# Rescheduling the feed-forward tail: output norm and residual through free PSUM banks, earlier square sums, and reordered SP transfers and Pool staging

A Trainium2 kernel in raw Bass, reviewed for correctness before it was run.

## The reference

~~~python
import jax, jax.numpy as jnp
from jax import lax
import numpy as np
D_MODEL = 1024
BATCH = 1
SEQ = 1024
DEPTH = 1
DEC_BATCH = 8
DEC_SEQ = 1
PAST_LEN = 8192
PAGE_SIZE = 128
CONV_DIM = D_MODEL // 2
CONV_WIDTH = 31
RET_HEADS = 4
RET_QK_DIM = 128
RET_V_DIM = 256
RET_QK_WIDTH = RET_HEADS * RET_QK_DIM
RET_V_WIDTH = RET_HEADS * RET_V_DIM
RET_CHUNK = 128
FFN_DIM = 4 * D_MODEL
ROPE_BASE = 10000.0
EPS = 1e-6
IN_SIZES = (CONV_DIM, CONV_DIM, RET_QK_WIDTH, RET_QK_WIDTH, RET_V_WIDTH, RET_V_WIDTH, D_MODEL, D_MODEL)
IN_COLS = sum(IN_SIZES)
IN_SPLITS = [int(s) for s in np.cumsum(IN_SIZES)[:-1]]
kernel_name = "gated_conformer_retention_decoder_step"
def rms_norm(x, w):
    xf = x.astype(jnp.float32)
    y = xf * lax.rsqrt(jnp.mean(xf * xf, axis=-1, keepdims=True) + EPS)
    return (y * w.astype(jnp.float32)).astype(x.dtype)
def layer_norm(x, w, b):
    xf = x.astype(jnp.float32)
    mu = jnp.mean(xf, axis=-1, keepdims=True)
    xc = xf - mu
    y = xc * lax.rsqrt(jnp.mean(xc * xc, axis=-1, keepdims=True) + EPS)
    return (y * w.astype(jnp.float32) + b.astype(jnp.float32)).astype(x.dtype)
def rotary(x, pos):
    half = x.shape[-1] // 2
    freqs = 1.0 / (ROPE_BASE ** jnp.linspace(0.0, 1.0, half, dtype=jnp.float32))
    ang = pos[:, None] * freqs[None, :]
    c = jnp.cos(ang)[None, :, None, :]
    s = jnp.sin(ang)[None, :, None, :]
    x1, x2 = x[..., :half], x[..., half:]
    return jnp.concatenate([x1 * c - x2 * s, x2 * c + x1 * s], axis=-1)
def log_gammas():
    return jnp.log1p(-jnp.exp2(-5.0 - jnp.arange(RET_HEADS, dtype=jnp.float32)))
def retention_chunk(S, q, k, v):
    C = q.shape[1]
    lg = log_gammas()
    idx = jnp.arange(C, dtype=jnp.float32)
    diff = idx[:, None] - idx[None, :]
    causal = diff >= 0
    expo = jnp.where(causal, diff, 0.0)
    decay = jnp.where(causal[None], jnp.exp(expo[None] * lg[:, None, None]), 0.0)
    scores = jnp.einsum('bihd,bjhd->bhij', q, k) * decay[None]
    intra = jnp.einsum('bhij,bjhe->bihe', scores, v)
    q_decay = jnp.exp((idx + 1.0)[:, None] * lg[None, :])
    cross = jnp.einsum('bihd,bhde->bihe', q, S) * q_decay[None, :, :, None]
    k_decay = jnp.exp((C - 1.0 - idx)[:, None] * lg[None, :])
    S_new = jnp.exp(C * lg)[None, :, None, None] * S + jnp.einsum(
        'bjhd,bjhe->bhde', k * k_decay[None, :, :, None], v)
    return S_new, intra + cross
def retention_scan(q, k, v, S0):
    B, T = q.shape[0], q.shape[1]
    chunk = RET_CHUNK if T % RET_CHUNK == 0 else T
    n = T // chunk
    def to_chunks(a):
        return jnp.moveaxis(a.reshape(B, n, chunk, a.shape[2], a.shape[3]), 1, 0)
    def step(S, qkv):
        qc, kc, vc = qkv
        return retention_chunk(S, qc, kc, vc)
    S_fin, o = lax.scan(step, S0, (to_chunks(q), to_chunks(k), to_chunks(v)))
    o = jnp.moveaxis(o, 0, 1).reshape(B, T, RET_HEADS, RET_V_DIM)
    return S_fin, o
def mixer(xn, conv_buf, ret_state, pos, w_in, w_dw, b_dw, conv_ln_w, conv_ln_b,
          w_conv_out, w_ret_out, w_o):
    B, T, _ = xn.shape
    proj = xn @ w_in
    a_val, a_gate, q, k, v, g, gate_a, gate_b = jnp.split(proj, IN_SPLITS, axis=-1)
    u = a_val * jax.nn.sigmoid(a_gate)
    full = jnp.concatenate([conv_buf.astype(u.dtype), u], axis=1)
    conv = lax.conv_general_dilated(
        full, w_dw[:, None, :], window_strides=(1,), padding='VALID',
        dimension_numbers=('NWC', 'WIO', 'NWC'), feature_group_count=CONV_DIM) + b_dw
    new_buf = full[:, full.shape[1] - (CONV_WIDTH - 1):]
    a_out = jax.nn.silu(layer_norm(conv, conv_ln_w, conv_ln_b)) @ w_conv_out
    qf = rotary(q.reshape(B, T, RET_HEADS, RET_QK_DIM).astype(jnp.float32), pos)
    kf = rotary(k.reshape(B, T, RET_HEADS, RET_QK_DIM).astype(jnp.float32), pos) * (RET_QK_DIM ** -0.5)
    vf = v.reshape(B, T, RET_HEADS, RET_V_DIM).astype(jnp.float32)
    S_new, o = retention_scan(qf, kf, vf, ret_state.astype(jnp.float32))
    o = o * lax.rsqrt(jnp.mean(o * o, axis=-1, keepdims=True) + EPS)
    o = o.reshape(B, T, RET_V_WIDTH).astype(xn.dtype)
    b_out = (jax.nn.silu(g) * o) @ w_ret_out
    merged = jax.nn.sigmoid(gate_a) * a_out + jax.nn.sigmoid(gate_b) * b_out
    return merged @ w_o, new_buf, S_new
def block(x, conv_buf, ret_state, pos, p):
    (n_mix_pre, n_mix_post, w_in, w_dw, b_dw, conv_ln_w, conv_ln_b, w_conv_out,
     w_ret_out, w_o, n_ffn_pre, n_ffn_post, w_up, w_down) = p
    m, new_buf, S_new = mixer(rms_norm(x, n_mix_pre), conv_buf, ret_state, pos, w_in, w_dw, b_dw,
                              conv_ln_w, conv_ln_b, w_conv_out, w_ret_out, w_o)
    h = x + rms_norm(m, n_mix_post)
    f = jnp.square(jax.nn.relu(rms_norm(h, n_ffn_pre) @ w_up)) @ w_down
    return h + rms_norm(f, n_ffn_post), new_buf, S_new
def setup_inputs(seed: int = 0) -> dict:
    key = jax.random.key(seed)
    ks = jax.random.split(key, 20)
    f32 = jnp.float32
    def nrm(k, shape, scale):
        return jax.random.normal(k, shape, f32) * scale
    def gain(k, n):
        return 1.0 + nrm(k, (DEPTH, n), 0.02)
    return {
        "x_prompt": nrm(ks[0], (BATCH, SEQ, D_MODEL), 1.0),
        "x_sample": nrm(ks[1], (DEC_BATCH, DEC_SEQ, D_MODEL), 1.0),
        "cache_conv": nrm(ks[2], (DEPTH, DEC_BATCH, CONV_WIDTH - 1, CONV_DIM), 0.5),
        "state_ret": nrm(ks[3], (DEPTH, DEC_BATCH, RET_HEADS, RET_QK_DIM, RET_V_DIM), 0.5),
        "norm_mix_pre": gain(ks[4], D_MODEL),
        "norm_mix_post": gain(ks[5], D_MODEL),
        "w_in": nrm(ks[6], (DEPTH, D_MODEL, IN_COLS), D_MODEL ** -0.5),
        "w_dw": nrm(ks[7], (DEPTH, CONV_WIDTH, CONV_DIM), CONV_WIDTH ** -0.5),
        "b_dw": nrm(ks[8], (DEPTH, CONV_DIM), 0.01),
        "conv_ln_w": gain(ks[9], CONV_DIM),
        "conv_ln_b": nrm(ks[10], (DEPTH, CONV_DIM), 0.01),
        "w_conv_out": nrm(ks[11], (DEPTH, CONV_DIM, D_MODEL), CONV_DIM ** -0.5),
        "w_ret_out": nrm(ks[12], (DEPTH, RET_V_WIDTH, D_MODEL), RET_V_WIDTH ** -0.5),
        "w_o": nrm(ks[13], (DEPTH, D_MODEL, D_MODEL), D_MODEL ** -0.5),
        "norm_ffn_pre": gain(ks[14], D_MODEL),
        "norm_ffn_post": gain(ks[15], D_MODEL),
        "w_ffn_up": nrm(ks[16], (DEPTH, D_MODEL, FFN_DIM), D_MODEL ** -0.5),
        "w_ffn_down": nrm(ks[17], (DEPTH, FFN_DIM, D_MODEL), FFN_DIM ** -0.5),
    }
def reference(x_prompt, x_sample, cache_conv, state_ret, norm_mix_pre, norm_mix_post, w_in,
              w_dw, b_dw, conv_ln_w, conv_ln_b, w_conv_out, w_ret_out, w_o, norm_ffn_pre,
              norm_ffn_post, w_ffn_up, w_ffn_down):
    B, T = x_prompt.shape[0], x_prompt.shape[1]
    Bs, Ts = x_sample.shape[0], x_sample.shape[1]
    pos_p = jnp.arange(T, dtype=jnp.float32)
    pos_s = PAST_LEN + jnp.arange(Ts, dtype=jnp.float32)
    zero_buf = jnp.zeros((B, CONV_WIDTH - 1, CONV_DIM), x_prompt.dtype)
    zero_S = jnp.zeros((B, RET_HEADS, RET_QK_DIM, RET_V_DIM), jnp.float32)
    xp, xs = x_prompt, x_sample
    conv_p, ret_p, conv_s, ret_s = [], [], [], []
    for l in range(DEPTH):
        p = (norm_mix_pre[l], norm_mix_post[l], w_in[l], w_dw[l], b_dw[l], conv_ln_w[l],
             conv_ln_b[l], w_conv_out[l], w_ret_out[l], w_o[l], norm_ffn_pre[l],
             norm_ffn_post[l], w_ffn_up[l], w_ffn_down[l])
        xp, cb, sp = block(xp, zero_buf, zero_S, pos_p, p)
        xs, cbs, ss = block(xs, cache_conv[l], state_ret[l], pos_s, p)
        conv_p.append(cb)
        ret_p.append(sp)
        conv_s.append(cbs)
        ret_s.append(ss)
    new_conv_prompt = jnp.stack(conv_p)
    new_ret_prompt = jnp.stack(ret_p)
    new_conv_sample = jnp.stack(conv_s)
    new_ret_sample = jnp.stack(ret_s)
    return (xp, xs, new_conv_prompt, new_ret_prompt, new_conv_sample, new_ret_sample)
_drawn_inputs = setup_inputs
def setup_inputs(seed=0):
    import zlib
    import numpy as np
    out = dict(_drawn_inputs(seed))
    spreads = {}
    factors = {'norm_mix_post': 3.626,
     'b_dw': 5.328,
     'conv_ln_w': 12.313,
     'conv_ln_b': 23.229,
     'norm_ffn_pre': 12.868,
     'norm_ffn_post': 17.837}
    for name, (base, spread) in spreads.items():
        noise = np.random.default_rng([zlib.crc32(name.encode()), seed]).standard_normal(out[name].shape)
        drawn = base * np.exp(spread * noise) if base else spread * noise
        out[name] = __import__('jax').numpy.asarray(drawn.astype(out[name].dtype))
    for name, factor in factors.items():
        out[name] = (out[name] * factor).astype(out[name].dtype)
    return out
~~~

## The kernel before

This version passed the check below.

Parts that the change does not touch are left out, as marked.

~~~python
from contextlib import ExitStack
import numpy as np
import concourse.bass as bass
from concourse import mybir
F32 = mybir.dt.float32
F32R = mybir.dt.float32r
ALU = mybir.AluOpType
ACT = mybir.ActivationFunctionType
P = 128
D_MODEL = 1024
SEQ = 1024
DEC = 8
T = SEQ + DEC
CHUNKS = 3
CH = T // CHUNKS
KT = D_MODEL // P
CONV_DIM = 512
CT = CONV_DIM // P
TAPS = 31
HIST = TAPS - 1
UW = HIST + T
HEADS = 4
PAIRS = HEADS // 2
DK = 128
DV = 256
RC = 128
NRC = SEQ // RC
FFN = 4096
EPS = 1e-6
PAST_LEN = 8192
ROPE_BASE = 10000.0
GAMMA = [1.0 - 2.0 ** (-5.0 - h) for h in range(HEADS)]
SLOT_TILES = 4
SLOT = SLOT_TILES * P
HT = T // 2
HC = HT // 2
QK = KT // 2
RING = 3
DIRECT = 2
UNITS = FFN // P // 2
GROUPS = UNITS // QK
UPV = UNITS - DIRECT
NV = UPV + UNITS
STEPS = 7
RAW = 4
HL = 2
V_PRE, V_POST, V_FPRE, V_FPOST, V_LNW, V_LNB, V_BDW, NVEC = 0, 8, 16, 24, 32, 36, 40, 44
G_XSTAT = 0
G_U, S_U = 1, 0
G_QKV, S_QKV = [9, 39], [16, 64]
G_G, S_G = [17, 47], [32, 80]
G_GA, S_GA = 21, 40
G_LNM, G_LNV = 25, 27
G_AOUT, S_AOUT = 31, 56
G_GB, S_GB = 51, 88
G_WO, S_WO = 67, 120
G_WOB, S_WOB = 71, 128
G_FFN, S_FFN = 77, 136
S_FAST = S_FFN + 4 * DIRECT
NSLOT = 264
def build(nc, xT, wseq, vecs, wdwT, cacheT, s_in, rope, mask_d, ident_d,
          yT, convp, convs, retp, rets):
    vscr = nc.dram_tensor("v_sample_scratch", (PAIRS, DEC, 2 * DV), F32, kind="Internal").ap()
    uscr = nc.dram_tensor("hidden_scratch", (GROUPS, STEPS, P, QK, HT), F32, kind="Internal").ap()
    hscr = nc.dram_tensor("h_scratch", (P, KT, T), F32, kind="Internal").ap()
    with ExitStack() as ctx:
# ... lines 67 to 73 left out
        def sem(name):
            return ctx.enter_context(nc.semaphore(name))
# ... lines 76 to 150 left out
        ps = ctx.enter_context(nc.psum_tensor("ps", [P, 8, 512], F32))
# ... lines 152 to 278 left out
        E_WOB = done(S_WOB - 1)
        E_FFN = E_WOB + 2 * CHUNKS + 2
        HALVES = (slice(0, HT), slice(HT, T))
        KHALVES = (slice(0, QK), slice(QK, KT))
        X_OF = ((0, 0, 0), (0, 1, 0), (1, 0, 1), (1, 1, 1), (1, 1, 0), (1, 0, 0), (0, 1, 1))
        BANKS = [(2, 0, 1)]
        while len(BANKS) < NV:
            a_, b_, c_ = BANKS[-1]
            BANKS.append((c_, a_, b_))
        def step_done(v, i):
            return 2 * (STEPS * v + i) + 2
        EV_UP_A = {"e1": 1, "e3": 2, "e4": 3, "e7": 4}
        EV_UP_D = {"e2": 1, "e5": 2, "e6a": 3, "e6b": 4}
        EV_DOWN = {"e1": 1, "e2": 2, "e3": 3, "e4": 4, "e5": 5, "e6a": 6, "e6b": 7, "e7": 8}
        def evicted(e, v, name):
            if v < UPV and name in EV_UP_A:
                e.wait_ge(ev_a, 4 * v + EV_UP_A[name])
            elif v < UPV:
                e.wait_ge(ev_d, 4 * v + EV_UP_D[name])
            else:
                e.wait_ge(ev_d, 4 * UPV + 8 * (v - UPV) + EV_DOWN[name])
        def pair(n):
            return ps[:, 2 * n:2 * n + 2, 0:HC]
        def two(ap):
            return ap.rearrange("p (s n) -> p s n", s=2)
        def raw_loads(v):
# ... lines 305 to 316 left out
        def hq_row(u, a):
            return hq_rows(u, a, a + 1).rearrange("p a n -> p (a n)")
        def stored(e, u):
            e.wait_ge(st_u[u % 2], 48 * (u // 2 + 1))
        def staged_h(n):
            b = n % 4
            return hq_g[:, 4 * b:4 * b + 4, :] if b < 2 else (stg_a, stg_b)[b - 2][:, 0:QK, HT:T]
        OP_SLOT = (0, 1, 3, 4, 5, 6, 2)
        DVE_LO, POOL_LO = (0, 2, 4, 5, 6), (1, 3)
        def lo_made(e, n):
# ... lines 327 to 329 left out
            else:
                e.wait_ge(c_lo, 2 * (len(DVE_LO) * g + DVE_LO.index(i)) + 2)
        def quad_lo(e, i, src, ks=slice(0, QK)):
            x, kh, th = X_OF[i]
            hi, lo = (t[:, KHALVES[kh], HALVES[th]][:, ks, :] for t in ((fx_h, fx_l), (tx_h, tx_l))[x])
            return e.tensor_tensor(lo, src[:, ks, :], hi.bitcast(F32), ALU.subtract)
        def taken(e, g, shift=0):
            e.wait_ge(ps_free[g % 2], shift + (g // 2 + 1))
        def free_set(pe, g, shift=0):
            if g >= 2:
                taken(pe, g - 2, shift)
        YD = 5
        RINGS = ((w_h[:, 0, :], w_l[:, 0, :]), (w_h[:, 1, :], w_l[:, 1, :]), (w2_h[:], w2_l[:]))
        DIRECT_W = RINGS + ((w3_h[:], w3_l[:]),)
        block = ctx.enter_context(nc.Block())
        @block.sync
        def _(sp):
            sp.dma_start(x_in[:, 0:4, 0:CH], xT[:, 0:4, 0:CH]).then_inc(x_ld[0], 16)
            sp.dma_start(x_in[:, :, CH:2 * CH], xT[:, :, CH:2 * CH]).then_inc(x_ld[1], 16)
            for s in range(RAW):
                sp.dma_start(raw[:, s, :], wseq[s]).then_inc(raw_ld[s], 16)
            sp.dma_start(x_in[:, :, 2 * CH:T], xT[:, :, 2 * CH:T]).then_inc(x_ld[2], 16)
            with sp.Fori(1, S_FAST // RAW + 1) as i:
                for s in range(RAW):
                    sp.wait_ge(w_split, i * RAW + (s - RAW + 1))
                    sp.dma_start(raw[:, s, :], wseq[bass.ds(i * RAW + s, 1)].rearrange("a p n -> (a p) n")
                                 ).then_inc(raw_ld[s], 16)
            sp.wait_ge(h_dve, CHUNKS)
            sp.wait_ge(h_pool, CHUNKS)
            sp.dma_start(hscr, h_res[:]).then_inc(h_sp, 16)
            def store_unit(u):
                g, j = divmod(u, QK)
                sp.wait_ge(t_u, 4 * u + 4)
                sp.dma_start(uscr[g, 0, :, j, :], hq_row(u, 0)).then_inc(st_u[u % 2], 16)
                sp.dma_start(uscr[g, 1:3, :, j, :].rearrange("s p n -> p s n"), hq_rows(u, 2, 4)
                             ).then_inc(st_u[u % 2], 16)
                sp.dma_start(uscr[g, 3:7, :, j, :].rearrange("s p n -> p s n"), hq_rows(u, 4, 8)
                             ).then_inc(st_u[u % 2], 16)
            def load_operand(n):
                g, i = divmod(n, STEPS)
                if n >= 4:
                    lo_made(sp, n - 4)
                sp.dma_start(staged_h(n), uscr[g, OP_SLOT[i]]).then_inc(stg_ld[n % 4], 16)
            store_unit(0)
            for v in range(NV):
                d = v - UPV
                p, g = d % 4, d // 4
                if v + 1 < NV:
                    n = S_FAST + 4 * (v + 1)
                    sp.wait_ge(s_op, 4 * v + 3)
                    sp.wait_ge(q_lo, STEPS * v + 1)
                    sp.dma_start(raw[:, 0, :], wseq[n]).then_inc(raw_ld[0], 16)
                    sp.wait_ge(s_op, 4 * v + 4)
                    sp.wait_ge(q_lo, STEPS * v + 2)
                    sp.dma_start(raw[:, 1, :], wseq[n + 1]).then_inc(raw_ld[1], 16)
                    sp.wait_ge(q_lo, STEPS * v + 4)
                    sp.dma_start(raw[:, 2, :], wseq[n + 2]).then_inc(raw_ld[2], 16)
                    sp.wait_ge(q_lo, STEPS * v + 5)
                    sp.dma_start(raw[:, 3, :], wseq[n + 3]).then_inc(raw_ld[3], 16)
                if v == UPV - 1:
                    stored(sp, UNITS - 3)
                    load_operand(0)
                    load_operand(1)
                    stored(sp, UNITS - 4)
                    load_operand(2)
                    load_operand(3)
                if d <= 0:
                    store_unit(v + 1)
                if d >= 0 and p == 1 and g + 1 < GROUPS:
                    stored(sp, UNITS - 2)
                    stored(sp, UNITS - 1)
                    for i in range(4):
                        load_operand(STEPS * (g + 1) + i)
                if v >= UPV - 1 and d % 4 == 3 and g + 1 < GROUPS:
                    for i in range(4, STEPS):
                        load_operand(STEPS * (g + 1) + i)
                if v == NV - 3:
                    lo_made(sp, STEPS * GROUPS - 1)
                    lo_made(sp, STEPS * (GROUPS - 1) + 3)
                    sp.dma_start(stg_a[:, 0:QK, HT:T], hscr[:, KHALVES[0], HALVES[0]]).then_inc(h_ld[0], 16)
                    sp.dma_start(stg_b[:, 0:QK, HT:T], hscr[:, KHALVES[1], HALVES[0]]).then_inc(h_ld[0], 16)
            sp.wait_ge(pm, step_done(NV - 1, 0))
            sp.dma_start(stg_a[:, 0:QK, 0:HT], hscr[:, KHALVES[0], HALVES[1]]).then_inc(h_ld[1], 16)
            sp.dma_start(stg_b[:, 0:QK, 0:HT], hscr[:, KHALVES[1], HALVES[1]]).then_inc(h_ld[1], 16)
            for t in range(2):
                sp.wait_ge(y_dve, t + 1)
                sp.dma_start(yT[:, 0:YD, HALVES[t]], fac[:, 0:YD, HALVES[t]]).then_inc(y_st, 16)
                sp.wait_ge(y_pool, t + 1)
                sp.dma_start(yT[:, YD:8, HALVES[t]], fac[:, YD:8, HALVES[t]]).then_inc(y_st, 16)
            sp.wait_ge(y_st, 16 * 4)
            sp.wait_ge(cv_out, 16 * 2)
            sp.wait_ge(rp_st, 16 * PAIRS)
            for s in range(2):
                sp.wait_ge(ss_st[s], 16 + 16 * (DEC // 2) * PAIRS)
            sp.wait_ge(vs_st, 16 * PAIRS)
        @block.gpsimd
        def _(pool):
            pool.memset(zero[:], 0.0).then_inc(z_init, 1)
            pool.wait_ge(z_init, 1)
# ... lines 429 to 460 left out
            def add_x(c):
                cs = slice(c * CH, (c + 1) * CH)
                pool.wait_ge(m_sc, 2 * c + 2)
                pool.tensor_tensor(h_res[:, 4:8, cs], mix[:, 4:8, cs], h_res[:, 4:8, cs], ALU.add
                                   ).then_inc(h_pool, 1)
            pool.wait_ge(xa_ld, 16)
            add_x(0)
# ... lines 468 to 479 left out
            def low(v, i):
# ... lines 481 to 483 left out
                pool.wait_ge(q_hi, q + 1)
                pool.tensor_tensor(lo, src, hi.bitcast(F32), ALU.subtract).then_inc(q_lo, 1)
            def staged_lo(n, half):
                pool.wait_ge(c_hi, n + 1)
                quad_lo(pool, n % STEPS, staged_h(n), slice(2 * half, 2 * half + 2)).then_inc(c_lp, 1)
            for v in range(NV):
                p, g = (v - UPV) % 4, (v - UPV) // 4
                for i in range(STEPS):
                    low(v, i)
                    if v >= UPV - 1 and p == 3 and g + 1 < GROUPS and i in (5, 6):
                        staged_lo(STEPS * (g + 1) + 1, i - 5)
                    if v >= UPV and p == 0 and i in (0, 1):
                        staged_lo(STEPS * g + 3, i)
            for t in range(2):
                ts = HALVES[t]
                f = fac[:, YD:8, ts]
                pool.wait_ge(f_g, 2 * t + 3)
                pool.wait_ge(f_rs, t + 1)
                pool.tensor_tensor(f, f, hms[:, ts].unsqueeze(1).broadcast_to([P, KT - YD, HT]), ALU.mult
                                   ).then_inc(y_p, 1)
                pool.wait_ge(h_ld[t], 32)
                pool.wait_ge(y_p, t + 1)
# ... lines 506 to 508 left out
        def _(pe):
            PARTS = ((0, 0), (0, 1), (1, 0))
            W = (w_h, w_l)
            XN = (xn_h, xn_l)
            pe.sem_inc(mm, HL)
            pe.sem_inc(ret_b, 1)
            def tile_mms(place_, sub, xs, k, g, first, last, chunks=range(CHUNKS), w=W):
# ... lines 516 to 520 left out
                return out
            def group8(g, slot, xs, gshift=0, sshift=0, between=None, before=None):
                free_set(pe, g, gshift)
                for half in range(2):
                    pe.wait_ge(w_split, sshift + (slot + half + 1))
                    for sub in range(SLOT_TILES):
# ... lines 527 to 532 left out
                        if between:
                            between(k)
            def stat_group(g, src, n, sem_):
                free_set(pe, g)
                for c in range(CHUNKS):
# ... lines 538 to 541 left out
            pe.wait_ge(x_one, 1)
            pe.matmul(pch(G_XSTAT, 0), ones[:], xsq[:, 0, 0:CH], start=True, stop=True).then_inc(x_st, 1)
            pe.wait_ge(x_sq, 2)
            for k in range(KT):
# ... lines 546 to 566 left out
            with pe.Fori(0, CT - 1) as i:
                group8(G_U + 2, S_U + 4, XN, i, i * 4)
                group8(G_U + 3, S_U + 6, XN, i, i * 4)
            def qkv(p, between=None):
                group8(G_QKV[p], S_QKV[p], XN, between=between)
                group8(G_QKV[p] + 1, S_QKV[p] + 2, XN)
# ... lines 573 to 657 left out
            def out_stats(p):
                def between(k):
                    i = k - 1
                    if not 0 <= i < 2 * CHUNKS:
# ... lines 662 to 678 left out
            with pe.Fori(0, 2) as i:
                for t in range(2):
# ... lines 681 to 690 left out
                    last.then_inc(mm, 1)
            def b_out(gs=0, ss=0, wait=False):
                g, slot = G_GB + 1, S_GB + 2
                free_set(pe, g, gs)
# ... lines 695 to 703 left out
            group8(G_GB, S_GB, XN, between=out_stats(1))
            b_out(wait=True)
            with pe.Fori(1, KT) as i:
                group8(G_GB, S_GB, XN, i, i * 4)
                b_out(i, i * 4)
            MG = (mg_h, mg_l)
# ... lines 710 to 716 left out
            def mix_stat(c):
# ... lines 718 to 722 left out
                pe.matmul(ps[:, 6 + c % 2, 0:CH], ones[:], gbuf[:, 3, c * CH:(c + 1) * CH],
                          start=True, stop=True).then_inc(m_st, 1)
            for c in range(CHUNKS):
                for half in range(2):
# ... lines 727 to 741 left out
            FX = (fx_h, fx_l)
# ... lines 743 to 772 left out
            OPS = ((fx_h, fx_l), (tx_h, tx_l))
# ... lines 774 to 783 left out
                    evicted(pe, v - 1, "e2")
                elif i == 3:
                    evicted(pe, v, "e1")
                elif i == 4:
                    evicted(pe, v, "e3")
                elif i == 5:
                    evicted(pe, v, "e4")
                elif i == 6:
                    evicted(pe, v, "e6b" if s else "e6a")
            def product(v, i, between=None):
                q = STEPS * v + i
                a, b, c = BANKS[v]
                n = (a, b, c, a, c, a, a)[i]
                x, kh, th = X_OF[i]
                pe.wait_ge(q_lo, q + 1)
                if v == 0 and 2 <= i <= 5:
                    pe.wait_ge(t_lo, i - 1)
                if v >= UPV and (v - UPV) % 4 == 0:
                    lo_made(pe, STEPS * ((v - UPV) // 4) + i)
                for s in range(2):
                    if s == 0 or i == 6:
                        bank_ready(v, i, s)
                    for kk in range(QK):
                        for m, (wa, xb) in enumerate(PARTS):
                            at_ = th * HT + s * HC
                            out = pe.matmul(ps[:, 2 * n + s, 0:HC], RINGS[q % RING][wa][:, kk * P:(kk + 1) * P],
                                            OPS[x][xb][:, QK * kh + kk, at_:at_ + HC],
                                            start=(i < 3 and kk == 0 and m == 0), stop=(kk == QK - 1 and m == 2),
                                            skip_group_check=True)
                    out.then_inc(pm, 1)
                    if between and s == 0:
                        between()
            def h_stat(t):
                if t == 0:
                    pe.wait_ge(hs_ad, 2 * KT)
                else:
                    pe.wait_ge(h_cp, 1)
                for s in range(2):
                    out = pe.matmul(ps[:, 6 + s, 0:HC], ones[:], hms[:, t * HT + s * HC:t * HT + (s + 1) * HC],
                                    start=True, stop=True)
                out.then_inc(h_st, 1)
            def f_ones(row, first, last, n):
                for s in range(2):
                    out = pe.matmul(ps[:, 2 * n + s, 0:HC], ones[:], hq_g[:, row, s * HC:(s + 1) * HC],
                                    start=first, stop=last)
                return out
            def f_stat_first():
                pe.wait_ge(f_ad, 6)
                pe.wait_ge(h_cp, 2)
                f_ones(0, True, True, 3).then_inc(f_st, 1)
            for v in range(NV):
                for i in range(STEPS):
                    product(v, i, f_stat_first if (v, i) == (NV - 1, STEPS - 1) else None)
                    if v == 3 and i in (2, 5):
                        h_stat(i // 3)
            pe.wait_ge(f_ad, 8)
            evicted(pe, NV - 1, "e2")
            f_ones(4, True, False, BANKS[NV - 1][1])
            pe.wait_ge(f_sq, 10)
            f_ones(7, False, True, BANKS[NV - 1][1]).then_inc(f_st, 1)
        @block.scalar
        def _(act):
            def rsqrt_mean(src, n, ln_sem, rs_sem, count):
                act.activation(src, src, ACT.Ln, bias=eps_b[:], scale=1.0 / n).then_inc(ln_sem, 1)
                act.wait_ge(ln_sem, count)
                return act.activation(src, src, ACT.Exp, scale=-0.5).then_inc(rs_sem, 1)
            act.dma_start(x_in[:, 4:8, 0:CH], xT[:, 4:8, 0:CH]).then_inc(x_ld[0], 16)
            act.preload_act_table_set("natural_log_exp_and_others")
            act.dma_start(vec[:], vecs).then_inc(cst_ld, 16)
            act.dma_start(ident[:], ident_d).then_inc(cst_ld, 16)
            act.dma_start(mask[:], mask_d).then_inc(cst_ld, 16)
# ... lines 855 to 867 left out
            def x_hi(c):
                if c == 0:
                    act.wait_ge(cst_ld, 48)
                for k in range(KT):
# ... lines 872 to 877 left out
                    act.activation(xn_h[:, k, c * CH:(c + 1) * CH], x_in[:, k, c * CH:(c + 1) * CH],
                                   ACT.Copy, scale=vec[:, V_PRE + k:V_PRE + k + 1]).then_inc(xn_hi, 1)
            x_square(0)
            x_square(1)
# ... lines 882 to 940 left out
            for j in range(CT):
# ... lines 942 to 945 left out
                act.activation(u_ext[:, j, 0:T], conv[:, j, :], ACT.Sigmoid,
                               bias=vec[:, V_LNB + j:V_LNB + j + 1],
                               scale=vec[:, V_LNW + j:V_LNW + j + 1]).then_inc(ln_sg, 1)
            taken(act, G_LNM + 1)
            act.activation(ma[:, 4, :], ma[:, 4, :], ACT.Sigmoid)
# ... lines 951 to 1150 left out
            def h_square(n):
                t, k = divmod(n, KT)
                if n:
                    act.wait_ge(hs_ad, n)
                act.activation(pair(3), two(h_res[:, k, HALVES[t]]), ACT.Square).then_inc(hs_sq, 1)
            def h_root(t):
                act.wait_ge(h_st, t + 1)
                act.activation(two(hms[:, HALVES[t]]), pair(3), ACT.Square,
                               bias=eps15_b[:], scale=EPS ** 0.5 / D_MODEL).then_inc(h_cp, 1)
            def next_high(v, i):
                if v + 1 < NV:
                    high(v + 1, i)
            def up_unit(v):
                u = v + DIRECT
                a, b, c = BANKS[v]
                def stat(n):
                    if v in (1, 2):
                        h_square(KT * (v - 1) + n)
                act.wait_ge(pm, step_done(v, 0))
                if u < UNITS - 2:
                    stored(act, u - 2)
                else:
                    act.wait_ge(h_sp, 16)
                act.activation(two(hq_row(u, 0)), pair(a), ACT.Copy).then_inc(ev_a, 1)
                high(v, 3)
                stat(0)
                high(v, 4)
                stat(1)
                act.wait_ge(pm, step_done(v, 2))
                act.activation(two(hq_row(u, 3)), pair(c), ACT.Copy).then_inc(ev_a, 1)
                high(v, 5)
                evicted(act, v, "e2")
                act.activation(hq_row(u, 0), hq_row(u, 0), ACT.Relu).then_inc(rl, 1)
                stat(2)
                if v == UPV - 1:
                    staged_hi(0)
                act.wait_ge(pm, step_done(v, 3))
                act.activation(two(hq_row(u, 2)), pair(a), ACT.Copy).then_inc(ev_a, 1)
                high(v, 6)
                stat(3)
# ... lines 1191 to 1201 left out
                act.activation(hq_rows(u, 2, 4), hq_rows(u, 2, 4), ACT.Square).then_inc(sq_u, 1)
                act.wait_ge(pm, step_done(v, 6))
                act.activation(two(hq_row(u, 1)), pair(a), ACT.Relu).then_inc(ev_a, 1)
                next_high(v, 2)
                evicted(act, v, "e7")
# ... lines 1207 to 1212 left out
                if v == UPV - 1:
                    staged_hi(2)
            def down_square(dst, m0, m1, t):
                act.activation(hq_g[:, dst:dst + m1 - m0, :], fac[:, m0:m1, HALVES[t]], ACT.Square).then_inc(f_sq, 1)
            def down_unit(v):
                d = v - UPV
# ... lines 1219 to 1234 left out
                if last:
                    act.wait_ge(f_ad, 1)
                    evicted(act, v - 1, "e7")
                    down_square(2, 4, 6, 0)
# ... lines 1239 to 1246 left out
                if last:
                    act.wait_ge(f_ad, 2)
                    down_square(6, 4, 6, 1)
                high(v, 5)
# ... lines 1251 to 1254 left out
                if last:
                    act.wait_ge(f_ad, 3)
                    evicted(act, v, "e2")
                    down_square(2, 6, 7, 0)
# ... lines 1259 to 1270 left out
            def down_gain(m, cols):
                act.activation(fac[:, m, cols], fac[:, m, cols], ACT.Copy, scale=vec[:, V_FPOST + m:V_FPOST + m + 1]
                               ).then_inc(f_g, 1)
            def f_rms(t, n):
                act.wait_ge(f_den, t + 1)
                act.activation(pair(n), pair(n), ACT.Ln).then_inc(f_ln, 1)
                act.wait_ge(f_ln, t + 1)
                act.activation(two(hms[:, HALVES[t]]), pair(n), ACT.Exp, scale=-0.5).then_inc(f_rs, 1)
                act.wait_ge(f_rs, t + 1)
                act.activation(pair(n), pair(n), ACT.Exp, scale=-0.5).then_inc(f_rp, 1)
            for v in range(UPV):
                up_unit(v)
            act.preload_act_table_set("natural_log_exp_and_others")
            for v in range(UPV, NV):
                down_unit(v)
            v = NV - 1
            evicted(act, v, "e5")
            down_square(3, 7, 8, 0)
            down_gain(5, slice(0, T))
            down_gain(6, HALVES[0])
            down_gain(7, HALVES[0])
            act.wait_ge(f_ad, 4)
            evicted(act, v, "e6b")
            down_square(6, 7, 8, 1)
            down_gain(7, HALVES[1])
            evicted(act, v, "e7")
            down_square(7, 6, 7, 1)
            down_gain(6, HALVES[1])
            f_rms(0, 3)
            f_rms(1, BANKS[v][1])
        @block.vector
        def _(dve):
            steps = [0]
            def step(instruction):
                instruction.then_inc(dve_c, 1)
                steps[0] += 1
                dve.wait_ge(dve_c, steps[0])
            dve.memset(ones[:], 1.0).then_inc(c_init, 1)
# ... lines 1309 to 1322 left out
            for c in range(CHUNKS):
# ... lines 1324 to 1330 left out
                for k in range(KT):
                    dve.wait_ge(xn_hi, c * KT + k + 1)
                    dve.scalar_tensor_tensor(xn_l[:, k, cs], x_in[:, k, cs], vec[:, V_PRE + k:V_PRE + k + 1],
                                             xn_h[:, k, cs].bitcast(F32), ALU.mult, ALU.subtract).then_inc(xn_lo, 1)
            HALF = SEQ // 2
            cursor = [0]
            def tap(j, k, shift=0, i=None):
                for half in range(2):
                    bank = ps[:, 6 + half, :]
# ... lines 1340 to 1407 left out
            for t in range(4):
# ... lines 1409 to 1412 left out
                if t < 3:
                    taps(7)
            def tile_sum(row, tiles, j, n):
                dve.wait_ge(ln_sum, n)
                first = tiles[:, 0, 0:T] if j == 1 else ma[:, row, :]
                dve.tensor_tensor(ma[:, row, :], first, tiles[:, j, 0:T], ALU.add).then_inc(ln_sum, 1)
            dve.wait_ge(cv_acc, 2 * TAPS * 3)
            dve.wait_ge(h_done, 2 * CT)
# ... lines 1421 to 1560 left out
            def m_norm(c):
# ... lines 1562 to 1567 left out
                dve.wait_ge(m_sc, 2 * c + 2)
                dve.tensor_tensor(h_res[:, 0:4, cs], mix[:, 0:4, cs], h_res[:, 0:4, cs], ALU.add).then_inc(h_dve, 1)
            def fx_lo_part(c):
                cs = slice(c * CH, (c + 1) * CH)
                for k in range(KT):
                    dve.wait_ge(fx_hi, c * KT + k + 1)
                    dve.scalar_tensor_tensor(fx_l[:, k, cs], h_res[:, k, cs], vec[:, V_FPRE + k:V_FPRE + k + 1],
                                             fx_h[:, k, cs].bitcast(F32), ALU.mult, ALU.subtract).then_inc(fx_lo, 1)
            wob_sum(0, 0)
            wob_sum(0, 1)
# ... lines 1578 to 1597 left out
            def hidden_sums(u):
                def row(a):
                    return hq_row(u, a)
                dve.wait_ge(sq_u, 2 * u + 2)
                dve.tensor_tensor(row(7), row(1), row(0), ALU.subtract).then_inc(t_u, 1)
                dve.tensor_tensor(row(4), row(3), row(1), ALU.subtract).then_inc(t_u, 1)
                dve.wait_ge(t_u, 4 * u + 1)
                dve.tensor_tensor(row(5), row(3), row(7), ALU.subtract).then_inc(t_u, 1)
                dve.wait_ge(t_u, 4 * u + 3)
                dve.tensor_tensor(row(6), row(2), row(5), ALU.subtract).then_inc(t_u, 1)
            hidden_sums(0)
            for i in range(2, 6):
# ... lines 1610 to 1625 left out
            def last_sum(v):
# ... lines 1627 to 1629 left out
                dve.tensor_tensor(sum_y[:], raw[:, 1, :], raw[:, 2, :], ALU.subtract).then_inc(s_op, 1)
            def staged_lo(n):
                for half in range(2):
                    dve.wait_ge(c_hi, n + 1)
                    quad_lo(dve, n % STEPS, staged_h(n), slice(2 * half, 2 * half + 2)).then_inc(c_lo, 1)
            def h_add(n):
# ... lines 1636 to 1638 left out
                if k:
                    dve.wait_ge(hs_ad, n)
                    dve.tensor_tensor(dst, pair(3), dst, ALU.add).then_inc(hs_ad, 1)
                else:
                    dve.tensor_copy(dst, pair(3)).then_inc(hs_ad, 1)
            def up_unit(v):
                u = v + DIRECT
                a, b, c = BANKS[v]
                def stat(n):
                    if v in (1, 2):
                        h_add(KT * (v - 1) + n)
                dve.wait_ge(pm, step_done(v, 1))
                evicted(dve, v, "e1")
                dve.tensor_tensor(two(hq_row(u, 0)), pair(b), two(hq_row(u, 0)), ALU.add).then_inc(ev_d, 1)
                stat(0)
                stat(1)
# ... lines 1655 to 1658 left out
                if v == UPV - 1:
                    staged_lo(0)
                dve.wait_ge(pm, step_done(v, 4))
                evicted(dve, v, "e4")
                dve.tensor_tensor(two(hq_row(u, 2)), pair(c), two(hq_row(u, 2)), ALU.add).then_inc(ev_d, 1)
                stat(4)
                evicted(dve, v, "e3")
                for s in range(2):
                    dve.wait_ge(pm, step_done(v, 5) - 1 + s)
                    h3 = two(hq_row(u, 3))[:, s, :]
                    dve.tensor_tensor(h3, ps[:, 2 * a + s, 0:HC], h3, ALU.add).then_inc(ev_d, 1)
                stat(5)
                first_sums(v + 1)
# ... lines 1672 to 1675 left out
            def down_unit(v):
# ... lines 1677 to 1679 left out
                a, b, c = BANKS[v]
                def add(m, t, n, after, fresh=False):
                    dst = two(fac[:, m, HALVES[t]])
                    dve.wait_ge(pm, after)
                    if fresh and g == 0:
                        dve.tensor_copy(dst, pair(n)).then_inc(ev_d, 1)
                    else:
                        dve.tensor_tensor(dst, pair(n), dst, ALU.add).then_inc(ev_d, 1)
                if v == UPV:
                    stored(dve, UNITS - 2)
# ... lines 1690 to 1695 left out
                add(m1, 0, b, step_done(v, 1))
                if v == UPV:
                    staged_lo(4)
                last_sum(v)
                if p == 0 and g:
                    staged_lo(STEPS * g + 5)
                if p == 3 and g + 1 < GROUPS:
                    staged_lo(STEPS * (g + 1))
                if v == NV - 1:
                    dve.wait_ge(f_sq, 5)
                    dve.tensor_tensor(hq_g[:, 0:2, :], hq_g[:, 0:2, :], hq_g[:, 2:4, :], ALU.add).then_inc(f_ad, 1)
                add(m2, 1, c, step_done(v, 2), True)
                if v == UPV:
                    staged_lo(5)
                if v == NV - 2:
                    dve.wait_ge(f_sq, 2)
                    dve.tensor_tensor(hq_g[:, 0:2, :], hq_g[:, 0:2, :], hq_g[:, 2:4, :], ALU.add).then_inc(f_ad, 1)
                if v == NV - 1:
                    dve.wait_ge(f_sq, 6)
                    dve.tensor_tensor(hq_g[:, 4:6, :], hq_g[:, 4:6, :], hq_g[:, 6:8, :], ALU.add).then_inc(f_ad, 1)
                add(m2, 0, a, step_done(v, 3), True)
                if p == 0:
                    staged_lo(STEPS * g + 6)
                if p == 3 and g + 1 < GROUPS:
                    staged_lo(STEPS * (g + 1) + 2)
                if v == NV - 2:
                    dve.wait_ge(f_sq, 4)
                    dve.tensor_tensor(hq_g[:, 4:6, :], hq_g[:, 4:6, :], hq_g[:, 6:8, :], ALU.add).then_inc(f_ad, 1)
                evicted(dve, v, "e4")
                add(m2, 0, c, step_done(v, 4))
                evicted(dve, v, "e3")
                for s in range(2):
                    dve.wait_ge(pm, step_done(v, 5) - 1 + s)
                    f = two(fac[:, m2, HALVES[1]])[:, s, :]
                    dve.tensor_tensor(f, ps[:, 2 * a + s, 0:HC], f, ALU.add).then_inc(ev_d, 1)
                    if v == NV - 1 and s == 0:
                        dve.wait_ge(f_sq, 8)
                        dve.wait_ge(f_ad, 4)
                        dve.tensor_tensor(hq_g[:, 0:2, :], hq_g[:, 0:2, :], hq_g[:, 2:4, :], ALU.add
                                          ).then_inc(f_ad, 1)
                        dve.wait_ge(f_ad, 5)
                        dve.tensor_tensor(hq_g[:, 0, :], hq_g[:, 0, :], hq_g[:, 1, :], ALU.add).then_inc(f_ad, 1)
                if v == UPV:
                    hidden_sums(UNITS - 1)
                if v + 1 < NV:
                    first_sums(v + 1)
                else:
                    dve.tensor_tensor(hq_g[:, 4, :], hq_g[:, 4, :], hq_g[:, 5, :], ALU.add).then_inc(f_ad, 1)
                    dve.wait_ge(f_ad, 7)
                    dve.wait_ge(f_sq, 9)
                    dve.tensor_tensor(hq_g[:, 4, :], hq_g[:, 4, :], hq_g[:, 6, :], ALU.add).then_inc(f_ad, 1)
                add(m1, 1, a, step_done(v, 6), True)
            def root_argument(t, n):
                dve.wait_ge(f_st, t + 1)
                dve.wait_ge(h_cp, t + 1)
                dve.scalar_tensor_tensor(pair(n), pair(n), 1.0 / D_MODEL, two(hms[:, HALVES[t]]),
                                         ALU.mult, ALU.add).then_inc(f_den, 1)
            def out_norm(t, n):
                dve.wait_ge(f_rp, t + 1)
                for m in range(YD):
                    f = two(fac[:, m, HALVES[t]])
                    out = dve.scalar_tensor_tensor(f, f, vec[:, V_FPOST + m:V_FPOST + m + 1], pair(n),
                                                   ALU.mult, ALU.mult)
                out.then_inc(y_n, 1)
            def out_residual(t):
                dve.wait_ge(y_n, t + 1)
                dve.wait_ge(h_ld[t], 32)
                f = fac[:, 0:QK, HALVES[t]]
                dve.tensor_tensor(f, f, stg_a[:, 0:QK, HALVES[1 - t]], ALU.add)
                f = fac[:, QK, HALVES[t]]
                dve.tensor_tensor(f, f, stg_b[:, 0, HALVES[1 - t]], ALU.add).then_inc(y_dve, 1)
            for v in range(UPV):
                if v == 0:
                    first_sums(0)
                up_unit(v)
            for v in range(UPV, NV):
                down_unit(v)
            root_argument(0, 3)
            out_norm(0, 3)
            root_argument(1, BANKS[NV - 1][1])
            out_residual(0)
            out_norm(1, BANKS[NV - 1][1])
            out_residual(1)
def rope_tables():
    half = DK // 2
    steps = np.linspace(0.0, 1.0, half, dtype=np.float32).astype(np.float64)
    freqs = np.float32(1.0) / (ROPE_BASE ** steps).astype(np.float32)
    pos = np.concatenate([np.arange(SEQ), np.full(DEC, PAST_LEN)]).astype(np.float32)
    ang = (pos[None, :] * freqs[:, None]).astype(np.float32).astype(np.float64)
    place = np.where(np.arange(T) < SEQ, np.arange(T) % RC + 1, 0)
    out = np.empty((PAIRS, 2, half, 4, T), np.float64)
    for p in range(PAIRS):
# ... lines 1788 to 1843 left out
def kernel(x_prompt, x_sample, cache_conv, state_ret, norm_mix_pre, norm_mix_post, w_in, w_dw, b_dw,
# ... lines 1845 to 1876 left out
    args = [nc.dram_tensor(f"{name}_dram", v.shape, mybir.dt.from_np(v.dtype), kind="ExternalInput").ap()
            for name, v in ins.items()]
    args += [nc.dram_tensor(f"{name}_dram", shape, F32, kind="ExternalOutput").ap() for name, shape in outs.items()]
# ... lines 1880 to 1889 left out
~~~

## The change

The change shortens the end of the kernel. The first half's mean square is closed before the last product, and its root is taken while that product runs. The output norm then writes per-tile results into PSUM pairs that are already free, and a residual add moves each one to SBUF so that the stores can start in smaller pieces. Earlier in the feed-forward part, the store of `h_res` moves into unit 3, the first staged operands are loaded ahead of the weight loads, and one Pool low-part staging moves one step later.

~~~diff
--- before.py
+++ after.py
@@ -353,11 +353,8 @@
                 for s in range(RAW):
                     sp.wait_ge(w_split, i * RAW + (s - RAW + 1))
                     sp.dma_start(raw[:, s, :], wseq[bass.ds(i * RAW + s, 1)].rearrange("a p n -> (a p) n")
                                  ).then_inc(raw_ld[s], 16)
-            sp.wait_ge(h_dve, CHUNKS)
-            sp.wait_ge(h_pool, CHUNKS)
-            sp.dma_start(hscr, h_res[:]).then_inc(h_sp, 16)
             def store_unit(u):
                 g, j = divmod(u, QK)
                 sp.wait_ge(t_u, 4 * u + 4)
                 sp.dma_start(uscr[g, 0, :, j, :], hq_row(u, 0)).then_inc(st_u[u % 2], 16)
@@ -373,8 +370,15 @@
             store_unit(0)
             for v in range(NV):
                 d = v - UPV
                 p, g = d % 4, d // 4
+                if v == UPV - 1:
+                    stored(sp, UNITS - 4)
+                    load_operand(2)
+                    load_operand(3)
+                    stored(sp, UNITS - 3)
+                    load_operand(0)
+                    load_operand(1)
                 if v + 1 < NV:
                     n = S_FAST + 4 * (v + 1)
                     sp.wait_ge(s_op, 4 * v + 3)
                     sp.wait_ge(q_lo, STEPS * v + 1)
@@ -385,15 +389,12 @@
                     sp.wait_ge(q_lo, STEPS * v + 4)
                     sp.dma_start(raw[:, 2, :], wseq[n + 2]).then_inc(raw_ld[2], 16)
                     sp.wait_ge(q_lo, STEPS * v + 5)
                     sp.dma_start(raw[:, 3, :], wseq[n + 3]).then_inc(raw_ld[3], 16)
-                if v == UPV - 1:
-                    stored(sp, UNITS - 3)
-                    load_operand(0)
-                    load_operand(1)
-                    stored(sp, UNITS - 4)
-                    load_operand(2)
-                    load_operand(3)
+                if v == 3:
+                    sp.wait_ge(h_dve, CHUNKS)
+                    sp.wait_ge(h_pool, CHUNKS)
+                    sp.dma_start(hscr, h_res[:]).then_inc(h_sp, 16)
                 if d <= 0:
                     store_unit(v + 1)
                 if d >= 0 and p == 1 and g + 1 < GROUPS:
                     stored(sp, UNITS - 2)
@@ -411,13 +412,19 @@
             sp.wait_ge(pm, step_done(NV - 1, 0))
             sp.dma_start(stg_a[:, 0:QK, 0:HT], hscr[:, KHALVES[0], HALVES[1]]).then_inc(h_ld[1], 16)
             sp.dma_start(stg_b[:, 0:QK, 0:HT], hscr[:, KHALVES[1], HALVES[1]]).then_inc(h_ld[1], 16)
             for t in range(2):
-                sp.wait_ge(y_dve, t + 1)
-                sp.dma_start(yT[:, 0:YD, HALVES[t]], fac[:, 0:YD, HALVES[t]]).then_inc(y_st, 16)
+                sp.wait_ge(y_dve, YD * t + 3)
+                sp.dma_start(yT[:, 0:3, HALVES[t]], fac[:, 0:3, HALVES[t]]).then_inc(y_st, 16)
+                if t == 0:
+                    sp.wait_ge(y_dve, YD)
+                    sp.dma_start(yT[:, 3:YD, HALVES[t]], fac[:, 3:YD, HALVES[t]]).then_inc(y_st, 16)
                 sp.wait_ge(y_pool, t + 1)
                 sp.dma_start(yT[:, YD:8, HALVES[t]], fac[:, YD:8, HALVES[t]]).then_inc(y_st, 16)
-            sp.wait_ge(y_st, 16 * 4)
+                if t == 1:
+                    sp.wait_ge(y_dve, 2 * YD)
+                    sp.dma_start(yT[:, 3:YD, HALVES[t]], fac[:, 3:YD, HALVES[t]]).then_inc(y_st, 16)
+            sp.wait_ge(y_st, 16 * 6)
             sp.wait_ge(cv_out, 16 * 2)
             sp.wait_ge(rp_st, 16 * PAIRS)
             for s in range(2):
                 sp.wait_ge(ss_st[s], 16 + 16 * (DEC // 2) * PAIRS)
@@ -491,10 +498,10 @@
                 for i in range(STEPS):
                     low(v, i)
                     if v >= UPV - 1 and p == 3 and g + 1 < GROUPS and i in (5, 6):
                         staged_lo(STEPS * (g + 1) + 1, i - 5)
-                    if v >= UPV and p == 0 and i in (0, 1):
-                        staged_lo(STEPS * g + 3, i)
+                    if v >= UPV and p == 0 and i in (1, 2):
+                        staged_lo(STEPS * g + 3, i - 1)
             for t in range(2):
                 ts = HALVES[t]
                 f = fac[:, YD:8, ts]
                 pool.wait_ge(f_g, 2 * t + 3)
@@ -789,9 +796,9 @@
                 elif i == 5:
                     evicted(pe, v, "e4")
                 elif i == 6:
                     evicted(pe, v, "e6b" if s else "e6a")
-            def product(v, i, between=None):
+            def product(v, i):
                 q = STEPS * v + i
                 a, b, c = BANKS[v]
                 n = (a, b, c, a, c, a, a)[i]
                 x, kh, th = X_OF[i]
@@ -810,10 +817,8 @@
                                             OPS[x][xb][:, QK * kh + kk, at_:at_ + HC],
                                             start=(i < 3 and kk == 0 and m == 0), stop=(kk == QK - 1 and m == 2),
                                             skip_group_check=True)
                     out.then_inc(pm, 1)
-                    if between and s == 0:
-                        between()
             def h_stat(t):
                 if t == 0:
                     pe.wait_ge(hs_ad, 2 * KT)
                 else:
@@ -826,15 +831,17 @@
                 for s in range(2):
                     out = pe.matmul(ps[:, 2 * n + s, 0:HC], ones[:], hq_g[:, row, s * HC:(s + 1) * HC],
                                     start=first, stop=last)
                 return out
-            def f_stat_first():
-                pe.wait_ge(f_ad, 6)
-                pe.wait_ge(h_cp, 2)
-                f_ones(0, True, True, 3).then_inc(f_st, 1)
             for v in range(NV):
                 for i in range(STEPS):
-                    product(v, i, f_stat_first if (v, i) == (NV - 1, STEPS - 1) else None)
+                    if (v, i) == (NV - 1, STEPS - 1):
+                        pe.wait_ge(f_ad, 7)
+                        pe.wait_ge(h_cp, 2)
+                        f_ones(0, True, False, 3)
+                        pe.wait_ge(f_sq, 8)
+                        f_ones(3, False, True, 3).then_inc(f_st, 1)
+                    product(v, i)
                     if v == 3 and i in (2, 5):
                         h_stat(i // 3)
             pe.wait_ge(f_ad, 8)
             evicted(pe, NV - 1, "e2")
@@ -1288,16 +1295,16 @@
             down_square(3, 7, 8, 0)
             down_gain(5, slice(0, T))
             down_gain(6, HALVES[0])
             down_gain(7, HALVES[0])
-            act.wait_ge(f_ad, 4)
+            act.wait_ge(f_ad, 5)
             evicted(act, v, "e6b")
             down_square(6, 7, 8, 1)
+            f_rms(0, 3)
             down_gain(7, HALVES[1])
             evicted(act, v, "e7")
             down_square(7, 6, 7, 1)
             down_gain(6, HALVES[1])
-            f_rms(0, 3)
             f_rms(1, BANKS[v][1])
         @block.vector
         def _(dve):
             steps = [0]
@@ -1701,82 +1708,99 @@
                     staged_lo(STEPS * g + 5)
                 if p == 3 and g + 1 < GROUPS:
                     staged_lo(STEPS * (g + 1))
                 if v == NV - 1:
-                    dve.wait_ge(f_sq, 5)
-                    dve.tensor_tensor(hq_g[:, 0:2, :], hq_g[:, 0:2, :], hq_g[:, 2:4, :], ALU.add).then_inc(f_ad, 1)
+                    fold(5, 0, 2, 2)
+                    fold(5, 0, 1, 1)
                 add(m2, 1, c, step_done(v, 2), True)
                 if v == UPV:
                     staged_lo(5)
                 if v == NV - 2:
-                    dve.wait_ge(f_sq, 2)
-                    dve.tensor_tensor(hq_g[:, 0:2, :], hq_g[:, 0:2, :], hq_g[:, 2:4, :], ALU.add).then_inc(f_ad, 1)
+                    fold(2, 0, 2, 2)
                 if v == NV - 1:
-                    dve.wait_ge(f_sq, 6)
-                    dve.tensor_tensor(hq_g[:, 4:6, :], hq_g[:, 4:6, :], hq_g[:, 6:8, :], ALU.add).then_inc(f_ad, 1)
+                    fold(6, 4, 2, 2)
                 add(m2, 0, a, step_done(v, 3), True)
                 if p == 0:
                     staged_lo(STEPS * g + 6)
                 if p == 3 and g + 1 < GROUPS:
                     staged_lo(STEPS * (g + 1) + 2)
                 if v == NV - 2:
-                    dve.wait_ge(f_sq, 4)
-                    dve.tensor_tensor(hq_g[:, 4:6, :], hq_g[:, 4:6, :], hq_g[:, 6:8, :], ALU.add).then_inc(f_ad, 1)
+                    fold(4, 4, 2, 2)
+                if v == NV - 1:
+                    fold(6, 4, 1, 1)
+                    fold(7, 0, 2, 1)
                 evicted(dve, v, "e4")
                 add(m2, 0, c, step_done(v, 4))
                 evicted(dve, v, "e3")
                 for s in range(2):
                     dve.wait_ge(pm, step_done(v, 5) - 1 + s)
                     f = two(fac[:, m2, HALVES[1]])[:, s, :]
                     dve.tensor_tensor(f, ps[:, 2 * a + s, 0:HC], f, ALU.add).then_inc(ev_d, 1)
-                    if v == NV - 1 and s == 0:
-                        dve.wait_ge(f_sq, 8)
-                        dve.wait_ge(f_ad, 4)
-                        dve.tensor_tensor(hq_g[:, 0:2, :], hq_g[:, 0:2, :], hq_g[:, 2:4, :], ALU.add
-                                          ).then_inc(f_ad, 1)
-                        dve.wait_ge(f_ad, 5)
-                        dve.tensor_tensor(hq_g[:, 0, :], hq_g[:, 0, :], hq_g[:, 1, :], ALU.add).then_inc(f_ad, 1)
                 if v == UPV:
                     hidden_sums(UNITS - 1)
                 if v + 1 < NV:
                     first_sums(v + 1)
-                else:
-                    dve.tensor_tensor(hq_g[:, 4, :], hq_g[:, 4, :], hq_g[:, 5, :], ALU.add).then_inc(f_ad, 1)
-                    dve.wait_ge(f_ad, 7)
-                    dve.wait_ge(f_sq, 9)
-                    dve.tensor_tensor(hq_g[:, 4, :], hq_g[:, 4, :], hq_g[:, 6, :], ALU.add).then_inc(f_ad, 1)
-                add(m1, 1, a, step_done(v, 6), True)
+                    add(m1, 1, a, step_done(v, 6), True)
+            folds = [0]
+            def fold(squares, row, shift, n):
+                dve.wait_ge(f_sq, squares)
+                dve.wait_ge(f_ad, folds[0])
+                dve.tensor_tensor(hq_g[:, row:row + n, :], hq_g[:, row:row + n, :],
+                                  hq_g[:, row + shift:row + shift + n, :], ALU.add).then_inc(f_ad, 1)
+                folds[0] += 1
             def root_argument(t, n):
                 dve.wait_ge(f_st, t + 1)
                 dve.wait_ge(h_cp, t + 1)
                 dve.scalar_tensor_tensor(pair(n), pair(n), 1.0 / D_MODEL, two(hms[:, HALVES[t]]),
                                          ALU.mult, ALU.add).then_inc(f_den, 1)
-            def out_norm(t, n):
+            reads = {}
+            def out_norm(t, m, n, dst):
                 dve.wait_ge(f_rp, t + 1)
-                for m in range(YD):
-                    f = two(fac[:, m, HALVES[t]])
-                    out = dve.scalar_tensor_tensor(f, f, vec[:, V_FPOST + m:V_FPOST + m + 1], pair(n),
-                                                   ALU.mult, ALU.mult)
-                out.then_inc(y_n, 1)
-            def out_residual(t):
-                dve.wait_ge(y_n, t + 1)
+                if dst in reads:
+                    dve.wait_ge(y_dve, reads[dst])
+                dve.scalar_tensor_tensor(pair(dst), two(fac[:, m, HALVES[t]]), vec[:, V_FPOST + m:V_FPOST + m + 1],
+                                         pair(n), ALU.mult, ALU.mult).then_inc(y_n, 1)
+            def out_residual(t, m, src):
+                dve.wait_ge(y_n, YD * t + m + 1)
                 dve.wait_ge(h_ld[t], 32)
-                f = fac[:, 0:QK, HALVES[t]]
-                dve.tensor_tensor(f, f, stg_a[:, 0:QK, HALVES[1 - t]], ALU.add)
-                f = fac[:, QK, HALVES[t]]
-                dve.tensor_tensor(f, f, stg_b[:, 0, HALVES[1 - t]], ALU.add).then_inc(y_dve, 1)
+                x = stg_a[:, m, HALVES[1 - t]] if m < QK else stg_b[:, m - QK, HALVES[1 - t]]
+                dve.tensor_tensor(two(fac[:, m, HALVES[t]]), pair(src), two(x), ALU.add).then_inc(y_dve, 1)
+                reads[src] = YD * t + m + 1
             for v in range(UPV):
                 if v == 0:
                     first_sums(0)
                 up_unit(v)
             for v in range(UPV, NV):
                 down_unit(v)
+            v = NV - 1
+            a, b, c = BANKS[v]
             root_argument(0, 3)
-            out_norm(0, 3)
-            root_argument(1, BANKS[NV - 1][1])
-            out_residual(0)
-            out_norm(1, BANKS[NV - 1][1])
-            out_residual(1)
+            fold(9, 4, 2, 1)
+            out_norm(0, 0, 3, c)
+            out_residual(0, 0, c)
+            dve.wait_ge(pm, step_done(v, 6))
+            f = two(fac[:, KT - 2, HALVES[1]])
+            dve.tensor_tensor(f, pair(a), f, ALU.add).then_inc(ev_d, 1)
+            out_norm(0, 1, 3, c)
+            evicted(dve, v, "e7")
+            out_norm(0, 2, 3, a)
+            out_residual(0, 1, c)
+            out_norm(0, 3, 3, c)
+            out_residual(0, 2, a)
+            root_argument(1, b)
+            out_norm(0, 4, 3, a)
+            out_residual(0, 3, c)
+            out_residual(0, 4, a)
+            out_norm(1, 0, b, 3)
+            out_norm(1, 1, b, a)
+            out_residual(1, 0, 3)
+            out_norm(1, 2, b, c)
+            out_residual(1, 1, a)
+            out_norm(1, 3, b, 3)
+            out_residual(1, 2, c)
+            out_norm(1, 4, b, a)
+            out_residual(1, 3, 3)
+            out_residual(1, 4, a)
 def rope_tables():
     half = DK // 2
     steps = np.linspace(0.0, 1.0, half, dtype=np.float32).astype(np.float64)
     freqs = np.float32(1.0) / (ROPE_BASE ** steps).astype(np.float32)
~~~

## The check

The check is the build for the chip, then a run in the instruction-level simulator with its race detector on. The run must end, and the outputs must be finite and agree with the reference within bounds. The ways it can end:

A. it passes
B. a data race: two accesses to the same memory (SBUF, PSUM or DRAM) that nothing orders, a PSUM bank conflict among them
C. a semaphore race: a wait that different increments can meet, or an increment or clear that is not ordered with a wait and can change what the wait sees
D. deadlock or hang: instructions wait on each other for ever, whether the build finds the cycle, the simulator stops, or the run times out
E. NaN or inf turns up in an output or on the way
F. wrong values: finite, but they differ from the reference by more than the check allows
G. a read of memory that was never written or still holds another tile's data, or an access out of bounds
H. the build refuses the kernel: no space, an operand or instruction that the hardware rules do not allow, or a check of the builder such as low-precision accumulation
I. the chip stops the program with an error

## The review, before the run

Constants: `UPV`=14, `NV`=30, last unit v=29. `BANKS` has period 3, so `BANKS[29]`=(0,1,2): a is banks 0–1, b 2–3, c 4–5, and pair 3 is banks 6–7.

**Fold counts.** `f_ad` is now 1 and 2 in v=28. In v=29, 3 is rows 0:2 += 2:4, 4 is row 0 += 1, 5 is rows 4:6 += 6:8, 6 is row 4 += 5, and 7 is row 0 += 2. The tail fold is 8, row 4 += 6.
- ACT rewrites row 6 after `act.wait_ge(f_ad, 5)`, which is the fold that read rows 6:8.
- Row 2 is rewritten after `f_ad` 3, and row 3 later on the same engine.
- PE reads row 0 at `f_ad` 7 and row 3 at `f_sq` 8, so tiles 0–7 are each counted once.
- Half 1 is row 4 (tiles 0–5 and 7) plus row 7 (tile 6).
- `fold` waits for its own previous count, so read-after-write is covered.

**Deadlock in the tail.** This place deserves the least trust, since e7 now sits behind `f_rp`.
- PE stops before product (29,6) for `f_ad` 7 and `f_sq` 8. These need e5 and step 4, not step 6.
- DVE waits for `f_sq` 7 before e5. The visible guards on that square are `f_ad` 3 and e2, both already met.
- `root_argument(0, 3)` needs `f_st` 1 and `h_cp` 1. `fold(9, ...)` needs square 9, which ACT issues before `f_rms(0, 3)`.
- `f_rms(0, 3)` comes before ACT's `evicted(act, v, "e7")`, so the first `out_norm` can run before e7.
- Square 10 needs e7, `f_st` 2 needs square 10, and `root_argument(1, b)` comes after e7. There is no cycle.
- `h_ld[0]` is issued at v=27 and does not depend on e7.

**PSUM reuse.**
- c: its last read is e5. ACT waits for e5 before square 8, PE waits for `f_sq` 8, and DVE waits for `f_st`, so the overwrite is ordered.
- a: `evicted(dve, v, "e7")` stands before its first `out_norm`, and PE has finished with it.
- Pair 3 as a destination for half 1: its last reader is `out_norm(0, 4, 3, a)`, and `out_residual(0, 4, a)` has waited for `y_n` 5. ACT's use ended at `f_rp` 1.
- Later reuse goes through `reads`: c waits 1, 2, 4; a waits 3, 5, 7; pair 3 waits 6. All match the issue order.
- PE's ones-matmuls for half 1 touch only b. DVE reaches b after `f_st` 2, and ACT after `f_den` 2.
- Each Vector instruction has at most one PSUM tensor input and writes fp32. This meets the one-PSUM-input rule of the Trainium skill's PSUM page.

**Output counts.** `y_n` and `y_dve` each run 1..10 in (t, m) order. SP waits for 3, 5, 8, 10. Six stores match `16 * 6`. `f_g` reaches 3 before half 0 and 5 before half 1. Pool on half 0 beside ACT and DVE on half 1 of `fac` is column-disjoint. The squares of tiles 0–5 finished before DVE overwrites `fac`.

**hscr store.** It is issued at v=3. The visible consumer of `h_sp` is ACT for units 14 and 15, at v=12 and v=13. Apart from the adds that SP waits for through `h_dve` and `h_pool`, the visible earlier uses of `h_res` are reads. No wait on SP before v=3 depends on it.

**Staged loads at v=13.** Unit 13's store was issued at the end of v=12, so `stored` cannot hang. Loads 0,1 keep the odd-parity wait, and loads 2,3 now have only the even one. The old code loaded `hq_g` after the odd wait alone and passed, so `hq_g` is the odd buffer and the stg halves the even one. The `hq_rows` body is hidden, so this is an inference. The DRAM reads touch units 0–3, whose stores reach SP through ACT's `stored`, DVE and `t_u`. The DVE reads of row 1 are covered by `t_u` 56.

**Pool staging.** The order of `c_lp` is unchanged. Step 3 waits for `lo_made`, and `low(v, 2)` needs only work older than step 3.

**Numerics.** The norm and residual keep their order of operations; only the square sum is regrouped.

Chances: A 86%, B 5%, C 1%, D 4%, E 1%, F 1%, G 1%, H 1%, I 0%.

Forecast: A

## The result

The version passed the check. It also gave the right result on a Trainium2 chip.

## Which parts matter

Each of these was run through the same check:

- the change without its part at lines 389 to 496 (from `if v == UPV - 1:`) of the kernel before: deadlocked ("DeadlockException: Deadlock detected! / simulate(): machine quiescent with 19 timeline(s) still parked — deadlock: /   core 0 I-11732: parked on SemWait { wait: SyncWait { sync_type: semaphore, id: 205, ant_name: Some("h_sp"), wait_mode: sem_ge_imm, wait_value: Some(16), wait_reg: None }, receive_overhead_ns: 8 }")
- the change without its part at lines 1711 to 1737 (from `dve.wait_ge(f_sq, 2)`) of the kernel before: failed with a data race ("RaceCondition: Single-core race (core 0) / READ(hq_g_92) without proper synchronization with prior op WRITE(hq_g_92) which is DVE instruction #1149, but this READ is only synchronized with DVE instructions through #1146. / Prior Instruction I-14717 : DVE TensorTensor wait:S[f_ad]>=0 out=[dt.float32@hq_g_92_set:[[4128, 128], [1, 1032]]] in=[dt.float32@hq_g_92_set:[[4128, 128], [1, 1032]], dt.float32@hq_g_92_set+1032:[[4128, 128], [1, 1032]]] op=AluOpType.add  update:S[f_ad]++1")

## Why

**Fold counter.** `down_unit` now sums squares through `fold`, which after its `f_sq` wait runs `dve.wait_ge(f_ad, folds[0])`. The two folds at v=28 leave `f_ad` at 2. At v=29, `fold(5, 0, 2, 2)` therefore waits for 2, and `fold(5, 0, 1, 1)`, which reads the rows just written, waits for 3.

The second leave-out run decides that this count is needed. It put back the old adds at v=28, and at v=29 three of those after the first two folds; the old adds raise `f_ad` without raising `folds[0]`. The first `fold` call then printed `wait:S[f_ad]>=0`, and its shape (1032 elements at offsets 0 and +1032, two rows of 516) is `fold(5, 0, 2, 2)`. The next fold would wait only for 1, which v=28 had already met. The detector reported a read of `hq_g_92` not ordered after that write. The message does not print the reader; by the code it is `fold(5, 0, 1, 1)`. Both are DVE instructions, so queue order did not count. The Trainium skill's page "VectorE: DVE Perf Modes" likewise says that an unguarded read after write on that engine can return stale data.

**Shifted counts on other engines.** The fold of row 1 into row 0, once number 6, is now number 4, so the fold that reads rows 6:8 moved to 5. ACT's `act.wait_ge(f_ad, 5)` follows it before rewriting row 6. Left at 4, that wait would no longer cover the fold by itself, but by the code the order would still hold: ACT's `evicted(act, v, "e5")` stands earlier on its queue, and DVE issues e5 after `fold(6, 4, 1, 1)` has waited for `f_ad` 5 (not run). PE's `pe.wait_ge(f_ad, 7)` is the fold that adds row 2, and `pe.wait_ge(f_sq, 8)` covers row 3.

**The `h_sp` store.** ACT's printed waiter is `act.wait_ge(h_sp, 16)` in `up_unit`, reached when u is 14, so at v=12. The printed producer is one SP store, now at v=3. SP's waits on that trip reach `q_lo` 26, work of unit 3, so the store comes first.

The first leave-out run kept the old store deleted but dropped the `if v == 3` block. No printed line then raised `h_sp`, and the run stopped with a wait parked on it. If `high` raises `q_hi` (its body is left out), a store placed at v=12 would hang too: SP first waits for `q_lo` 88, and `high(12, 3)` stands after ACT's `h_sp` wait (not run).

**Tail order.** On DVE, `out_norm(0, 0, 3, c)` now stands before e7 and waits for `f_rp` 1. On ACT, `f_rms(0, 3)` stands before `evicted(act, v, "e7")`. PE signals `f_st` 1 before product (29,6). None of these three waits for e7, so there is no cycle through e7. With `f_rms(0, 3)` left in its old place after that wait, DVE would wait for ACT and ACT for DVE (not run).

**PSUM reuse.** Pair c is free after e5, pair a after `evicted(dve, v, "e7")`, and pair 3 after the last half-0 norm. Later overwrites use `dve.wait_ge(y_dve, reads[dst])`: 1, 2, 4 for c, 3, 5, 7 for a, and 6 for pair 3.

**Stores.** `y_dve` runs 1 to 10, SP waits for 3, 5, 8 and 10, and six stores match `16 * 6`.

**Not settled.** No run isolates the PSUM reuse, the split stores, the swapped operand loads or the Pool shift. The first leave-out run reverted several of these together and stopped at `h_sp`. Which units use `hq_g` rests on inference, since `hq_rows` is left out.

## On a chip

The result states that this version also gave the right result on a Trainium2 chip, so value correctness there is shown for that run. Whether the PSUM accesses stay apart under every timing rests on the semaphore lines in the code; the Trainium skill's page "PSUM — Partial Sum Buffer" says that two engines on one bank and quadrant at once raise an error and can return wrong data.

## The review in hindsight

The forecast of A was right. The deciding steps were numbering `f_ad` from 1 to 8 across both units and all three engines, and placing `f_rms(0, 3)` ahead of ACT's e7 wait. The line "`fold` waits for its own previous count, so read-after-write is covered" names the protection whose mismatch produced the race in the second leave-out run.

The `h_sp` paragraph checked that SP reaches the store in time. It did not say that the moved store is the only printed producer of that semaphore, which is what the first leave-out run exposed.

The claim that PE's waits "need e5 and step 4, not step 6" also depended on the left-out end of ACT's `down_unit`, which ACT runs before square 8. The review did not mark that as an assumption there; the pass bears it out.

## What to carry to other kernels

When a wait takes its target from a build-time counter, check that every increment of that semaphore also raises the counter; one pair of uncounted adds was enough to turn a fold's wait into one already met. A Vector instruction that reads what the one just before it on the queue wrote still needs that wait. When a store that signals other engines is moved, check that one copy remains and that every wait ahead of it on its queue can be met before its consumer's wait.
